# A change to a kernel

A Trainium2 kernel in Tile. Each change is traced through the code before it is run; then its result is given, and at the end why.

## The inputs

From the reference program:

~~~python
D_MODEL = 1024
BATCH = 1
SEQ = 128
DEPTH = 1
DEC_BATCH = 1
DEC_SEQ = 1024
PAST_LEN = 128
GRID_W = 64
NH_M = 4
DH_M = D_MODEL // NH_M
D_MLSTM = NH_M * DH_M
CHUNK = 64
N_Q = 8
N_KV = 2
G_Q = N_Q // N_KV
DH_A = 128
D_ATT_Q = N_Q * DH_A
D_ATT_KV = N_KV * DH_A
N_FREQ = DH_A // 4
ROPE_BASE = 10000.0
D_FF = 4 * D_MODEL
Q_BLOCK = 128
EPS = 1e-6
ALPHA = (2 * DEPTH) ** 0.25
BETA = (8 * DEPTH) ** -0.25
SPLITS = (D_MLSTM, D_MLSTM, D_MLSTM, D_MLSTM, 4 * NH_M, D_ATT_Q, D_ATT_KV, D_ATT_KV, D_MODEL, D_MODEL)
D_IN = sum(SPLITS)
kernel_name = 'hybrid_mlstm_gqa_dit_step'
_first_inputs = setup_inputs
_narrow_inputs = setup_inputs
~~~

The reference program's inputs, by name, type and shape:

~~~text
x_prompt: float32 [1, 128, 1024]
x_sample: float32 [1, 1024, 1024]
cache_k: float32 [1, 1, 128, 2, 128]
cache_v: float32 [1, 1, 128, 2, 128]
state_C: float32 [1, 1, 2, 4, 256, 256]
state_n: float32 [1, 1, 2, 4, 256]
state_m: float32 [1, 1, 2, 4]
c: float32 [1, 1024]
c_ctx: float32 [1024]
w_mod: float32 [1, 1024, 6144]
b_mod: float32 [1, 6144]
w_in: float32 [1, 1024, 7696]
b_gates: float32 [1, 16]
mlstm_norm_g: float32 [1, 1024]
q_norm_g: float32 [1, 128]
k_norm_g: float32 [1, 128]
w_bm: float32 [1, 1024, 1024]
w_ba: float32 [1, 1024, 1024]
w_out: float32 [1, 1024, 1024]
ln1_g: float32 [1, 1024]
ln1_b: float32 [1, 1024]
w_up: float32 [1, 1024, 4096]
w_down: float32 [1, 4096, 1024]
ln2_g: float32 [1, 1024]
ln2_b: float32 [1, 1024]
~~~

## The kernel

This version passes the check below. Parts that the changes do not touch are left out, as marked.

~~~python
from contextlib import ExitStack
import numpy as np
import concourse.bass as bass
import concourse.tile as tile
from concourse import mybir
from concourse._compat import with_exitstack
F32 = mybir.dt.float32
F32R = mybir.dt.float32r
AF = mybir.ActivationFunctionType
ALU = mybir.AluOpType
AX = mybir.AxisListType
D = 1024
KT = 8
NT = 9
NS = 8
TB = 384
NTB = 3
NFB = 16
SORD = (0, 1, 2, 6, 7, 8, 3, 4, 5)
NH = 4
DH = 256
DFF = 4096
EPS = 1e-6
ALPHA = 2.0 ** 0.25
NEG = -1e30
RESERVE = 26.0
PRIME = 8
QM, KM, VM, OM, GT, QA, KA, VA, GM, GA = 0, 1024, 2048, 3072, 4096, 4112, 5136, 5392, 5648, 6672
# ... lines 29 to 37 left out
):
    nc = tc.nc
    PSUM = bass.MemoryType.PSUM
    w_mod, w_in, w_bm, w_ba, w_out, w_up, w_down = (
        a[0] for a in (w_mod, w_in, w_bm, w_ba, w_out, w_up, w_down)
    )
    def pool(stack, name, bufs=1, **kw):
        return stack.enter_context(tc.tile_pool(name=name, bufs=bufs, reuse_waits="tile", **kw))
    def f(ap):
        return ap.bitcast(F32)
    cst = pool(ctx, "cst")
    tp = pool(ctx, "tp", 6)
    wp = pool(ctx, "wp", 4)
    rp = pool(ctx, "rp", 2)
    dr = pool(ctx, "dr", 1, space=bass.MemoryType.DRAM)
    def load(out, in_):
        nc.sync.dma_start(out=out, in_=in_)
    def store(out, in_):
        nc.sync.dma_start(out=out, in_=in_)
    def split(hi, lo, src):
        nc.scalar.activation(out=hi, in_=src, func=AF.Copy)
        nc.vector.tensor_tensor(out=lo, in0=src, in1=f(hi), op=ALU.subtract)
    def mm3(out, terms, start=True, stop=True):
        n = len(terms)
        for i, ((ah, al), (bh, bl)) in enumerate(terms):
            nc.tensor.matmul(out, lhsT=ah, rhs=bh, start=start and i == 0, stop=False)
            nc.tensor.matmul(out, lhsT=ah, rhs=bl, start=False, stop=False)
            nc.tensor.matmul(out, lhsT=al, rhs=bh, start=False, stop=stop and i == n - 1)
    def mm3g(out, terms, step, cost):
        n = len(terms)
        for i in range(0, n, step):
            mm3(out, terms[i:i + step], i == 0, i + step >= n)
            yield cost * step * 3
    def wslot(views, shape, wpool=None, tag="w"):
        raw = rp.tile([128, 1024], F32, tag="raw", name="raw")
        rv = raw[:].rearrange("p (k n) -> p k n", n=shape)
        for c0, ap in views:
            load(rv[:, :, c0:c0 + ap.shape[2]], ap)
        wpool = wpool or wp
        hi = wpool.tile([128, 1024], F32R, tag=tag + "h", name="wh")
        lo = wpool.tile([128, 1024], F32R, tag=tag + "l", name="wl")
        split(hi[:], lo[:], raw[:])
        return hi[:].rearrange("p (k n) -> p k n", n=shape), lo[:].rearrange("p (k n) -> p k n", n=shape)
    def kview(w):
        return w.rearrange("(k p) n -> p k n", p=128)
    def w_token(w, cols):
        v = kview(w)
        slots = []
        for q in range(4):
            views, c0 = [], 0
            for a, n in cols:
                views.append((c0, v[:, 2 * q:2 * q + 2, a:a + n]))
                c0 += n
            slots.append(wslot(views, 512))
        return [(slots[k // 2][0][:, k % 2, :], slots[k // 2][1][:, k % 2, :]) for k in range(KT)]
    def w_pair(w, a):
        v = kview(w)
        slots = [wslot([(0, v[:, 4 * q:4 * q + 4, a:a + 256])], 256) for q in range(2)]
        return [[(slots[k // 4][0][:, k % 4, 128 * m:128 * m + 128],
                  slots[k // 4][1][:, k % 4, 128 * m:128 * m + 128]) for k in range(KT)] for m in range(2)]
    def t_alloc():
        hi = tp.tile([128, KT, TB], F32R, tag="t", name="th")
        lo = tp.tile([128, KT, TB], F32R, tag="t", name="tl")
        return hi, lo
    def t_cols(t, k, s):
        o = (s % 3) * 128
        return t[0][:, k, o:o + 128], t[1][:, k, o:o + 128]
    ident = cst.tile([128, 128], F32, name="ident")
    sel = cst.tile([128, 2], F32, name="sel")
    mask = cst.tile([128, 2, 128], F32, name="mask")
    modT = cst.tile([128, 48, 2], F32, name="modT")
    sc1p = cst.tile([128, 8, 2], F32, name="sc1p")
    sc2p = cst.tile([128, 8, 2], F32, name="sc2p")
    bmT = cst.tile([128, 48], F32, name="bmT")
    silu = cst.tile([128, KT, 32], F32, name="silu")
    mgn = cst.tile([128, 24], F32, name="mgn")
    mg = mgn[:, 0:8]
    gq = cst.tile([128, 128], F32, name="gq")
    gk = cst.tile([128, 128], F32, name="gk")
    tmA = cst.tile([128, NT, 4, 4], F32, name="tmA")
    tmW = cst.tile([128, NT, 2, 4], F32, name="tmW")
    dec = cst.tile([128, 2, 4, NT], F32, name="dec")
    mhalf = cst.tile([128, 4], F32, name="mhalf")
    nc.gpsimd.memset(mhalf[:], -0.5)
    gmod = dr.tile([2, 2, 1024], F32, name="gmod")
    def mod_finish(n, ps, mmt, psx, tagx, brow, half=None):
# ... lines 124 to 127 left out
        if n // 2 in (2, 5):
            row = psx.tile([128, 512], F32, tag=tagx, name="modrow")
# ... lines 130 to 132 left out
        else:
            nb = w // 128
            b0 = a // 128
            mt = psx.tile([128, 4, 2], F32, tag=tagx, name="modt")
# ... lines 137 to 142 left out
    def xrow(s):
        return x_sample[0, 128 * s:128 * s + 128, :] if s < NS else x_prompt[0]
# ... lines 145 to 148 left out
    fmp = pool(stf, "fmp", 3, side="right")
# ... lines 150 to 152 left out
    def gtile(shape=(128, 512)):
        return psg.tile(list(shape), F32, tag="g", name="g")
    def ttile(shape):
        return ps1.tile(list(shape), F32, tag="t", bufs=1, name="pt")
    def modulate(dst, s, srct, scp, sh0, tt):
        g = 0 if s < NS else 1
        for b in range(2):
# ... lines 160 to 172 left out
    def ctile(shape):
        tag, bufs = (("kv", 2), ("t", 1), ("kv", 2))[rot[0] % 3]
        rot[0] += 1
        return ps1.tile(list(shape), F32, tag=tag, bufs=bufs, name="pc")
    kvd = [[dr.tile([128, 514], F32, name=f"kvd{h}_{s}") for s in range(NT)] for h in range(NH)]
    qd = [[dr.tile([128, 2, TB], F32, name=f"qd{h}_{b}") for b in range(NTB)] for h in range(NH)]
    hmd = [[dr.tile([128, 2, 128], F32, name=f"hmd{h}_{s}") for s in range(NT)] for h in range(NH)]
    ud = dr.tile([2, 2, 4, 1152], F32, name="ud")
    dd = dr.tile([2, 4, NT], F32, name="dd")
    qTd = [[dr.tile([128, 4, 128], F32, name=f"qTd{j}_{s}") for s in range(NT)] for j in range(2)]
    kTd = [dr.tile([128, 2, 128], F32, name=f"kTd{s}") for s in range(NT)]
    vd = [dr.tile([128, 256], F32, name=f"vd{s}") for s in range(NT)]
    gad = {nm: [[dr.tile([128, 2, TB], F32, name=f"{nm}{p}_{b}") for b in range(NTB)] for p in range(4)]
           for nm in ("om", "gm", "ga")}
    pad = [[dr.tile([128, 2, TB], F32, name=f"pa{p}_{b}") for b in range(NTB)] for p in range(4)]
    y0d = [dr.tile([128, D], F32, name=f"y0d{s}") for s in range(3)]
    x1d = [dr.tile([128, D], F32, name=f"x1d{s}") for s in range(NT)]
    bsd = [[dr.tile([128, 2, 258], F32, name=f"bs{h}_{s}") for s in range(NS)] for h in range(NH)]
    C512, C384 = 0.2135, 0.16
    def proj_kv(h):
        w = w_token(w_in, [(KM + 256 * h, 256), (VM + 256 * h, 256)])
        yield 0
        for s in range(NT):
            g = gtile()
            yield from mm3g(g[:], [(t_cols(hT[s // 3], k, s), w[k]) for k in range(KT)], 2, C512)
            kv = stgs[-1].tile([128, 514], F32, tag="kv", name="kvs")
            nc.vector.tensor_copy(out=kv[:, 0:512], in_=g[:])
            nc.gpsimd.memset(kv[:, 512:513], 1.0)
            nc.gpsimd.memset(kv[:, 513:514], 0.0)
            store(kvd[h][s][:], kv[:])
    def proj_pair(a, dst):
        w = w_pair(w_in, a)
        yield 0
        for b in range(NTB):
            for m in range(2):
                g = gtile()
                yield from mm3g(g[:, 0:TB], [(w[m][k], (hT[b][0][:, k, :], hT[b][1][:, k, :])) for k in range(KT)], 2, C384)
                st = fmp.tile([128, TB], F32, tag="fm", name="fm")
                nc.vector.tensor_copy(out=st[:], in_=g[:, 0:TB])
                store(dst[b][:, m, :], st[:])
    def mod_late(n, half):
        a = 512 * n + 256 * half
        ps = gtile((128, 256))
        for q in range(2):
            raw = rp.tile([128, 1024], F32, tag="raw", name="raw")
            rv = raw[:].rearrange("p (k n) -> p k n", n=256)
            load(rv, wm[:, 4 * q:4 * q + 4, a:a + 256])
            for k in range(4):
                nc.tensor.matmul(ps[32 * k:32 * k + 32, :], lhsT=silu[:, 4 * q + k, :], rhs=rv[:, k, :], start=q == 0, stop=q == 1)
            yield 0.5
        brow = None
        if n // 2 in (2, 5):
            brow = stgs[-1].tile([128, 514], F32, tag="kv", name="brow")[0:2, 0:256]
            load(brow, b_mod[0, a:a + 256].partition_broadcast(2))
        mmt = stgs[-1].tile([128, 514], F32, tag="kv", name="mmt")[:, 0:256]
        nc.vector.tensor_copy(out=mmt, in_=ps[:])
        yield 0
        yield 0
        mod_finish(n, None, mmt, ps1, "t", brow, half)
    def run(gen):
        for _ in gen:
            pass
    hT = [t_alloc() for _ in range(NTB)]
    gw = ctx.enter_context(ExitStack())
    gwp = pool(gw, "gwp", 1)
    wgr = gwp.tile([128, KT, 16], F32, name="wgr")
    wgh = gwp.tile([128, KT, 4, 32], F32R, name="wgh")
    wgl = gwp.tile([128, KT, 4, 32], F32R, name="wgl")
    IG = gwp.tile([36, 1152], F32, name="IG")
    FF = gwp.tile([36, 1152], F32, name="FF")
    bg = gwp.tile([128, 1], F32, name="bg")
    m0 = gwp.tile([36, 1], F32, name="m0")
# ... lines 245 to 248 left out
    def gate_mm(g, b, ks, start, stop):
        mm3(g[:, 0:TB], [((wgh[:, k, :, :].rearrange("p g r -> p (g r)"), wgl[:, k, :, :].rearrange("p g r -> p (g r)")),
                          (hT[b][0][:, k, :], hT[b][1][:, k, :])) for k in ks], start, stop)
    with ExitStack() as s0:
        p0 = pool(s0, "p0", 1)
        cT = p0.tile([128, 2, KT], F32, name="cT")
        load(cT[:, 0, :], c.rearrange("b (p k) -> p (b k)", k=KT))
        load(cT[:, 1, :], c_ctx.rearrange("(p k) -> p k", k=KT))
        sg = p0.tile([128, 2, KT], F32, name="sg")
# ... lines 258 to 260 left out
        bml = p0.tile([72, 128], F32, name="bml")
        def mod_load(n, q):
            ch = p0.tile([128, 4, 512], F32, tag="ch", bufs=4, name="ch")
            load(ch[:], wm[:, 4 * q:4 * q + 4, 512 * n:512 * n + 512])
            return ch
        def mod_mm(n, chs):
            ps = ps1.tile([128, 512], F32, tag="kv", bufs=2, name="pm")
            for q in range(2):
                for k in range(4):
                    nc.tensor.matmul(ps[32 * k:32 * k + 32, :], lhsT=silu[:, 4 * q + k, :], rhs=chs[q][:, k, :],
                                     start=q == 0, stop=q == 1)
            mmt = p0.tile([128, 4, 128], F32, tag="hf", bufs=2, name="mmt")[:].rearrange("p a b -> p (a b)")
            mod_finish(n, ps, mmt, ps1, "t", None)
# ... lines 274 to 281 left out
        for j, src in enumerate((0, 8, 4, 12)):
# ... lines 283 to 292 left out
        wz = p0.tile([128, D], F32, tag="xt", bufs=2, name="wz")[:].rearrange("p (k j r) -> p k j r", k=KT, j=4)
        nc.gpsimd.memset(wz, 0.0)
        for j, src in enumerate((0, 8, 4, 12)):
            nc.gpsimd.tensor_copy(out=wz[:, :, j, 0:4], in_=wgr[:, :, src:src + 4])
        split(wgh[:], wgl[:], wz)
        xT = p0.tile([128, 4, 1152], F32, name="xT")
        for s in range(NT):
            g = 0 if s < NS else 1
            o = (s % 3) * 128
            if s % 2:
                xt = p0.tile([128, D], F32, tag="xt", bufs=2, name="xt")
            else:
                xt = rp.tile([128, D], F32, tag="raw", name="xt")
# ... lines 306 to 310 left out
            hf = p0.tile([128, 4, 128], F32, tag="hf", bufs=2, name="hf")
# ... lines 312 to 325 left out
        go = ps1.tile([128, 2, 512], F32, tag="o", bufs=1, name="go")
        gs = ps1.tile([128, 512], F32, tag="s", bufs=1, name="gs")
# ... lines 328 to 334 left out
        for b in range(NTB):
            cuts = ((0, TB, 0),) if b < 2 else ((0, 256, 0), (256, TB, 1))
            for k in range(4, KT):
                hf = p0.tile([128, 4, 128], F32, tag="hf", bufs=2, name="hf")[:].rearrange("p a b -> p (a b)")
# ... lines 339 to 352 left out
    with ExitStack() as sg_:
        gp = pool(sg_, "gp", 1)
        T1 = gp.tile([36, 1152], F32, name="T1")
        BB = gp.tile([36, 1152], F32, name="BB")
        MM = gp.tile([36, 1152], F32, name="MM")
        MI = gp.tile([36, NT], F32, name="MI")
        K1 = gp.tile([128, 1152], F32, name="K1")
        K2 = gp.tile([64, 1152], F32, name="K2")
        UW = gp.tile([36, 2, 1152], F32, name="UW")
# ... lines 362 to 378 left out
        def cv(ap):
            return ap.rearrange("p (c t) -> p c t", t=128)
# ... lines 381 to 392 left out
        for d in range(2):
            store(o_m[0, 0, d].rearrange("(p o) -> p o", o=1), MM[32 * d:32 * d + 4, 1151:1152])
        def nat(dst, r, op):
            op(dst[r:r + 4, :], slice(0, 4), slice(0, 1152))
        def rows(src, dst, r0, op):
            op(dst[r0:r0 + 4], src[0:4, :])
            op(dst[r0 + 32:r0 + 36, 0:1024][:, ::-1], src[32:36, 0:1024])
            op(dst[r0 + 32:r0 + 36, 1024:1152][:, ::-1], src[32:36, 1024:1152])
        def ex(scale):
            return lambda o, i: nc.scalar.activation(out=o, in_=i, func=AF.Exp, scale=scale)
        nc.vector.tensor_tensor(out=cv(T1[:]), in0=cv(BB[:]), in1=MI[:].unsqueeze(2).to_broadcast([36, NT, 128]), op=ALU.add)
        rows(T1, UW[:, 1, :], 0, ex(1.0))
        decs = gp.tile([36, NT], F32, name="decs")
# ... lines 406 to 433 left out
    def mt(shape, tag, bufs=1, dt_=F32):
        return mp.tile(list(shape), dt_, tag=tag, bufs=bufs, name=tag)
    def load_kv(h, s):
        kv = mt([128, 514], "kvt", 2)
        load(kv[:], kvd[h][s][:])
        vh, vl = mt([128, 258], "vh", 2, F32R), mt([128, 258], "vl", 2, F32R)
        split(vh[:], vl[:], kv[:, 256:514])
        return kv, (vh, vl)
    def kv_update(kv, v, h, s, d):
        wk = mt([128, 256], "wk")
        nc.vector.tensor_scalar(wk[:], kv[:, 0:256], tmW[:, s, d, h:h + 1], None, ALU.mult)
        wh, wl = mt([128, 256], "wkh", 2, F32R), mt([128, 256], "wkl", 2, F32R)
        split(wh[:], wl[:], wk[:])
        out = []
        for m in range(2):
            ps = ps1.tile([128, 512], F32, tag="kv", bufs=2, name="kvp")
            sl = slice(128 * m, 128 * m + 128)
            mm3(ps[:, 0:258], [((wh[:, sl], wl[:, sl]), (v[0][:], v[1][:]))])
            out.append(ps)
        return out
    def load_state(dst, h, d):
        load(dst[:, :, 0:256], state_C[0, 0, d, h].rearrange("(k p) e -> p k e", p=128))
        nc.gpsimd.tensor_copy(out=dst[:, :, 256:257], in_=mgn[:, 8 + 8 * d + 2 * h:10 + 8 * d + 2 * h].unsqueeze(2))
        nc.gpsimd.memset(dst[:, :, 257:258], 0.0)
    def mlstm(h):
# ... lines 459 to 493 left out
        def finish_h(s, hs):
            pt = ttile([128, 2, 128])
            for m in range(2):
                nc.tensor.transpose(pt[:, m, :], hs[:, 128 * m:128 * m + 128], ident[:])
            ho = mt([128, 2, 128], "ho", 2)
            for m in range(2):
                nc.scalar.activation(out=ho[:, m, :], in_=pt[:, m, :], func=AF.Copy, scale=mg[:, 2 * h + m:2 * h + m + 1])
            store(hmd[h][s][:], ho[:])
# ... lines 502 to 504 left out
        for s in range(NT):
# ... lines 506 to 509 left out
            sp = ps1.tile([128, 512], F32, tag="s", bufs=1, name="sp")
# ... lines 511 to 516 left out
            if sample:
# ... lines 518 to 522 left out
                qh, ql = mt([128, 2, 2, 128], "qh", 1, F32R), mt([128, 2, 2, 128], "ql", 1, F32R)
                split(qh[:], ql[:], qw[:])
                sts = []
                for nm, src in (("f", fw), ("b", bw)):
                    th, tl = mt([128, 2, 258], "sth" + nm, 1, F32R), mt([128, 2, 258], "stl" + nm, 1, F32R)
                    split(th[:], tl[:], src[:])
                    sts.append((th, tl))
            yield 1
            if pend is not None:
                finish_h(*pend)
            if s + 1 < NT:
                nxt_in = first(s + 1)
                yield 1
            op = ps1.tile([128, 2, 512], F32, tag="o", bufs=1, name="op")
# ... lines 537 to 545 left out
            ha = mt([128, 256], "ha")
            nc.scalar.activation(out=ha[:], in_=op[:, 0, 0:256], func=AF.Copy, scale=r[:, 0:1])
            hs = mt([128, 256], "hs", 2)
            nc.vector.scalar_tensor_tensor(out=hs[:], in0=op[:, 1, 0:256], scalar=r[:, 1:2], in1=ha[:], op0=ALU.mult, op1=ALU.add)
# ... lines 550 to 556 left out
            if sample:
                if s < NS - 1:
                    ps = kv_update(kv, v, h, s, 0)
                    nxt = mt([128, 2, 258], "st", 3)
                    for m in range(2):
                        nc.vector.scalar_tensor_tensor(out=nxt[:, m, :], in0=fw[:, m, :], scalar=dec[:, 0, h, s:s + 1],
                                                       in1=ps[m][:, 0:258], op0=ALU.mult, op1=ALU.add)
                    fw = nxt
                    yield 1
            else:
                for d in range(2):
                    ps = kv_update(kv, v, h, s, d)
                    fin = mt([128, 2, 258], "st", 3)
                    for m in range(2):
                        nc.scalar.activation(out=fin[:, m, :], in_=ps[m][:, 0:258], func=AF.Copy)
                    store(o_C[0, 0, d, h].rearrange("(k p) e -> p k e", p=128), fin[:, :, 0:256])
                    nc.gpsimd.tensor_copy(out=mgn[:, 8 + 8 * d + 2 * h:10 + 8 * d + 2 * h], in_=fin[:, :, 256])
                    yield 1
            pend = (s, hs)
        if h == NH - 1:
            pt = ttile([16, 128])
            nc.tensor.transpose(pt[:], mgn[:, 8:24], ident[:])
            no = mt([16, 128], "no")
            nc.vector.tensor_copy(out=no[:], in_=pt[:])
            store(o_n[0, 0].rearrange("d h (k p) -> (d h k) p", p=128), no[:])
        finish_h(*pend)
        yield 1
    def qk_prep(ps, nh, gain, s, dst, cache_out=None):
        n = nh * 128
        xq = mt([128, 4, 128], "xq", 4)
        nc.scalar.activation(out=xq[:, 0:nh, :], in_=ps[:, 0:n], func=AF.Copy)
        xq = xq[:, 0:nh, :]
        ss = mt([128, 4], "qss", 2)
# ... lines 590 to 595 left out
        nc.vector.tensor_tensor(out=xq, in0=xq, in1=gain[:].unsqueeze(1).to_broadcast([128, nh, 128]), op=ALU.mult)
        if cache_out is not None:
            store(cache_out, xq)
        if s < NS:
            cs = mt([128, 2, 128], "cs", 2)
# ... lines 601 to 611 left out
        def fin():
            pt = ttile([128, 4, 128])
            for i in range(nh):
                nc.tensor.transpose(pt[:, i, :], xq[:, i, :], ident[:])
            qs = mt([128, 4, 128], "qs")
            nc.scalar.activation(out=qs[:, 0:nh, :], in_=pt[:, 0:nh, :], func=AF.Copy)
            store(dst, qs[:, 0:nh, :])
        return fin
    def tok_prep(cols, each):
        w = w_token(w_in, [(cols, 512)])
        yield 0
        fin = []
        for s in range(NT):
            g = gtile()
            gen = mm3g(g[:], [(t_cols(hT[s // 3], k, s), w[k]) for k in range(KT)], 2, C512)
            for i, t in enumerate(gen):
                yield t
                if i == 3 and len(fin) == 2:
                    fin.pop(0)()
            fin.append(each(g, s))
        late.extend(fin)
    def proj_q(j):
        yield from tok_prep(QA + 512 * j, lambda g, s: qk_prep(g, 4, gq, s, qTd[j][s][:]))
    def kva(g, s):
        va = mt([128, 256], "va", 1)
        nc.scalar.activation(out=va[:], in_=g[:, 256:512], func=AF.Copy)
        store(vd[s][:], va[:])
        if s == NS:
            store(o_cv[0, 0].rearrange("t h d -> t (h d)"), va[:])
        return qk_prep(g, 2, gk, s, kTd[s][:], o_ck[0, 0] if s == NS else None)
    FT, FP = 9 * 24 * C512, 6 * 24 * C384
    done = set()
    late = []
    def filler():
        mods = [mod_late(n, half) for n in range(4, 12) for half in range(2)]
        jobs = []
        for h in range(1, NH):
            jobs += [(proj_kv(h), 36), (proj_pair(QM + 256 * h, qd[h]), 24)]
            jobs += [(tok_prep(KA, kva), 36), (proj_q(0), 36), (proj_q(1), 36)][h - 1:h]
        for nm, a in (("om", OM), ("gm", GM), ("ga", GA)):
            jobs += [(proj_pair(a + 256 * p, gad[nm][p]), 24) for p in range(4)]
        for i, (j, n) in enumerate(jobs):
            if i == 0:
                next(j)
            md = None
            nx = jobs[i + 1][0] if i + 1 < len(jobs) else None
            for c, t in enumerate(j):
                if c == n - PRIME and nx is not None:
                    next(nx)
                if c in (5, 11) and late:
                    late.pop(0)()
                yield t
                if c == 8 and mods:
                    md = mods.pop(0)
                if c >= 8 and c % 2 and md is not None:
                    x = next(md, None)
                    if x is None:
                        md = None
                    else:
                        yield x
            while late and nx is None:
                late.pop(0)()
            done.add(i)
        for m in mods:
            yield from m
        nc.vector.tensor_scalar(sc2p[:], modT[:, 32:40, :], 1.0, None, ALU.add)
    fill = filler()
    left = [6 * FT + 15 * FP - RESERVE]
    def pull(t):
        while t > 0:
            x = next(fill, None)
            if x is None:
                return
            t -= x
            left[0] -= x
    units = NH * (7 + 1 + 9 * 4)
    for h in range(NH):
        while h and 3 * h - 2 not in done:
            pull(0.1)
        for _ in mlstm(h):
            pull(left[0] / max(units, 1))
            units -= 1
    st1.close()
    st2 = ctx.enter_context(ExitStack())
    ps2 = pool(st2, "ps2", 1, space=PSUM)
    ap_ = pool(st2, "ap", 1)
    haT = []
    def at(shape, tag, bufs=1, dt_=F32):
        return ap_.tile(list(shape), dt_, tag=tag, bufs=bufs, name=tag)
    def t2(shape):
        return psg.tile(list(shape), F32, tag="g", name="t2")
    KH = at([128, 2, 1152], "kh", 1, F32R)
    KL = at([128, 2, 1152], "kl", 1, F32R)
    VH = at([128, NT, 256], "vh", 1, F32R)
    VL = at([128, NT, 256], "vl", 1, F32R)
    def prologue():
        for g in range(2):
# ... lines 709 to 713 left out
            for j in range(2):
                sl = slice(512 * g, 512 * g + 512)
                split(KH[:, j, sl].rearrange("p (s t) -> p s t", t=128), KL[:, j, sl].rearrange("p (s t) -> p s t", t=128),
                      kv[:, :, j, :])
        ck = at([128, 1152], "pe", 2)
# ... lines 719 to 721 left out
        for j in range(2):
            nc.tensor.transpose(pt[:, j, :], ck[:, 128 * j:128 * j + 128], ident[:])
        split(KH[:, :, 1024:1152], KL[:, :, 1024:1152], pt[:])
        for g in range(3):
            vf = at([128, 1152], "pe", 2)
# ... lines 727 to 730 left out
            yield 3
            split(VH[:, 3 * g:3 * g + 3, :], VL[:, 3 * g:3 * g + 3, :], vv)
        pf = at([128, 1152], "pe", 2)
        load(pf[:, 0:256], kTd[NS][:].rearrange("p j t -> p (j t)"))
        load(pf[:, 256:512], vd[NS][:])
        yield 3
        pkv.extend([wp.tile([128, 1024], F32R, tag="wh", name="pkh"), wp.tile([128, 1024], F32R, tag="wl", name="pkl")])
        split(pkv[0][:, 0:512], pkv[1][:, 0:512], pf[:, 0:512])
    pkv = []
    def gsplit(hi, lo, src):
        nc.gpsimd.tensor_copy(out=hi, in_=src)
        nc.gpsimd.tensor_tensor(out=lo, in0=src, in1=f(hi), op=ALU.subtract)
    def haT_out(hq, c0, pv):
        done_, n = 0, pv.shape[1]
        while done_ < n:
            b, o = divmod(c0 + done_, TB)
            w = min(n - done_, TB - o)
            split(haT[b][0][:, hq, o:o + w], haT[b][1][:, hq, o:o + w], pv[:, done_:done_ + w])
            done_ += w
    def load_q(hq, s0, n):
        q = at([128, 2, 128], "qf", 2)
        for i in range(n):
            load(q[:, i, :], qTd[hq // 4][s0 + i][:, hq % 4, :])
        return q
    qblk, pblk, pexp = {}, {}, {}
    units = [(b, hq, i) for b in range(4) for hq in range(8) for i in range(2)]
    def att_s(u):
# ... lines 758 to 764 left out
        sa = ps2.tile([128, 2, 512], F32, tag="sa", bufs=2, name="sa")
        sb = ps2.tile([128, 512], F32, tag="sb", bufs=1, name="sb")
        for ch in (2, 0, 1):
            sl = slice(ch * TB, ch * TB + TB)
            out = sb[:, 0:TB] if ch == 2 else sa[:, ch, 0:TB]
            mm3(out, [((qh[:], ql[:]), (KH[:, j, sl], KL[:, j, sl]))])
        nm = at([128, 2], "nm", 3)
        rs = at([128, 2], "rs", 3)
        pe = at([128, 1152], "pe", 2)
        nc.vector.tensor_reduce(nm[:, 1:2], sb[:, 0:TB], AX.X, ALU.max, negate=True)
        nc.vector.tensor_reduce(nm[:, 0:1], sa[:, :, 0:TB], AX.XY, ALU.max, negate=True)
        nc.vector.tensor_tensor(out=nm[:, 0:1], in0=nm[:, 0:1], in1=nm[:, 1:2], op=ALU.min)
        nc.scalar.activation(out=pe[:, 768:1152], in_=sb[:, 0:TB], func=AF.Exp, bias=nm[:, 0:1], accum_out=rs[:, 1:2])
        nc.scalar.activation(out=pe[:, 0:768].rearrange("p (c n) -> p c n", n=TB), in_=sa[:, :, 0:TB], func=AF.Exp,
                             bias=nm[:, 0:1], accum_out=rs[:, 0:1])
        nc.vector.tensor_tensor(out=rs[:, 0:1], in0=rs[:, 0:1], in1=rs[:, 1:2], op=ALU.add)
        nc.vector.reciprocal(out=rs[:, 0:1], in_=rs[:, 0:1])
        nc.gpsimd.tensor_scalar(pe[:], pe[:], rs[:, 0:1], 1.0, ALU.mult, ALU.mult)
        pexp[u] = pe
    def att_t(u, g):
        b, hq, i = units[u]
        if i == 0:
            pblk[u // 2, g] = (at([128, 3, 256], "ph", 6, F32R), at([128, 3, 256], "pl", 6, F32R))
        hi, lo = pblk[u // 2, g]
        pt = t2([128, 3, 128])
        for k in range(3):
            kt = 3 * g + k
            nc.tensor.transpose(pt[:, k, :], pexp[u][:, kt * 128:kt * 128 + 128], ident[:])
        split(hi[:, :, i * 128:i * 128 + 128], lo[:, :, i * 128:i * 128 + 128], pt[:])
    def att_v(n):
        b, hq, _ = units[2 * n]
        j = hq // 4
        pv = ps2.tile([128, 512], F32, tag="v", bufs=1, name="pv")
        for kt in range(NT):
            hi, lo = pblk[n, kt // 3]
            sl = slice(128 * j, 128 * j + 128)
            mm3(pv[:, 0:256], [((VH[:, kt, sl], VL[:, kt, sl]), (hi[:, kt % 3, :], lo[:, kt % 3, :]))], kt == 0, kt == NT - 1)
            yield
        haT_out(hq, 256 * b, pv[:, 0:256])
        yield
    def att_prompt(j):
        raw = rp.tile([128, 1024], F32, tag="raw", name="pq")
        qf, pe = raw[:, 0:512], raw[:, 512:1024]
        load(qf, qTd[j][NS][:].rearrange("p h t -> p (h t)"))
        qh = wp.tile([128, 1024], F32R, tag="wh", name="pqh")[:, 0:512]
        ql = wp.tile([128, 1024], F32R, tag="wl", name="pql")[:, 0:512]
        gsplit(qh, ql, qf)
        yield
        sp = t2([128, 4, 128])
        for i in range(4):
            sl = slice(128 * i, 128 * i + 128)
            mm3(sp[:, i, :], [((qh[:, sl], ql[:, sl]), (pkv[0][:, 128 * j:128 * j + 128], pkv[1][:, 128 * j:128 * j + 128]))])
        nm = at([128, 4], "pnm", 2)
        rs = at([128, 4], "prs", 2)
        nc.vector.tensor_reduce(nm[:], sp[:], AX.X, ALU.max, negate=True)
        for i in range(4):
            nc.scalar.activation(out=pe[:, 128 * i:128 * i + 128], in_=sp[:, i, :], func=AF.Exp, bias=nm[:, i:i + 1],
# ... lines 822 to 829 left out
        hi, lo = pkv[0][:, 512:1024], pkv[1][:, 512:1024]
# ... lines 831 to 837 left out
    def prompt_all():
        for j in range(2):
            yield from att_prompt(j)
    def step(gen, n):
        for _ in range(n):
            if gen is not None:
                next(gen, None)
# ... lines 845 to 851 left out
    haT.extend(t_alloc() for _ in range(NTB))
    pr = prompt_all()
    NU = len(units)
# ... lines 855 to 881 left out
    def dt_(shape, tag, bufs=1, ty=F32):
        return dp.tile(list(shape), ty, tag=tag, bufs=bufs, name=tag)
    def g3t(shape=(128, 512)):
        return ps3.tile(list(shape), F32, tag="g", name="g3")
    def t3(shape):
        return ps3t.tile(list(shape), F32, tag="t", name="t3")
    def resident(w, feature, qs=range(8)):
        v = kview(w)
        out = []
        for q in qs:
            wpl = wp if q < 4 else xw
            if feature:
                p, half = q // 2, q % 2
                out.append(wslot([(0, v[:, 4 * half:4 * half + 4, 256 * p:256 * p + 256])], 256, wpl))
            else:
                half, kq = q // 4, q % 4
                out.append(wslot([(0, v[:, 2 * kq:2 * kq + 2, 512 * half:512 * half + 512])], 512, wpl))
        return out
    def feat(ws, m, k):
        hi, lo = ws[2 * (m // 2) + k // 4]
        c0 = 128 * (m % 2)
        return hi[:, k % 4, c0:c0 + 128], lo[:, k % 4, c0:c0 + 128]
    def make_hmo(b, t, hs=range(NH)):
        for h in hs:
            om = dt_([128, 2, TB], "m", 8)
            hm = dt_([128, 2, TB], "m", 8)
            load(om[:], gad["om"][h][b][:])
            for i in range(3):
                load(hm[:, :, 128 * i:128 * i + 128], hmd[h][3 * b + i][:])
            nc.scalar.activation(out=om[:], in_=om[:], func=AF.Sigmoid)
            nc.vector.tensor_tensor(out=om[:], in0=om[:], in1=hm[:], op=ALU.mult)
            split(t[0][:, 2 * h:2 * h + 2, :], t[1][:, 2 * h:2 * h + 2, :], om[:])
    def x_alloc():
        return (t2x.tile([128, KT, TB], F32R, tag="x", name="xh"), t2x.tile([128, KT, TB], F32R, tag="x", name="xl"))
# ... lines 916 to 932 left out
    for b in range(NTB):
        mg_ = mrg[b]
        for p in range(4):
# ... lines 936 to 946 left out
            if b + 1 < NTB:
                make_hmo(b + 1, hmo[b + 1], (p,))
    def ln_stats(st, mk):
        mv = mk([128, 2], "bmv", 2)
        nc.vector.bn_aggr(out=mv[:], in_=st[:].rearrange("p a b -> p (a b)"))
        rs = mk([128, 1], "brs", 2)
        nc.gpsimd.tensor_scalar(rs[:], mv[:, 1:2], EPS, None, ALU.add)
        nc.gpsimd.tensor_tensor(out=rs[:], in0=rs[:], in1=mhalf[:, 0:1], op=ALU.pow)
        return mv, rs
    def layer_norm(y, mk, gain, bias):
        st = mk([128, 2, 6], "bst", 2)
        for i in range(2):
            nc.vector.bn_stats(out=st[:, i, :], in_=y[:, 512 * i:512 * i + 512])
        mv, rs = ln_stats(st, mk)
        nc.vector.scalar_tensor_tensor(out=y, in0=y, scalar=mv[:, 0:1], in1=gain, op0=ALU.subtract, op1=ALU.mult)
        nc.vector.scalar_tensor_tensor(out=y, in0=y, scalar=rs[:], in1=bias, op0=ALU.mult, op1=ALU.add)
    x1s = {}
    def modulate2(s, tt=None):
        if s // 3 not in h2T:
            h2T[s // 3] = t_alloc()
        hf = dt_([128, KT, 128], "m", 8)
        modulate(hf, s, x1s[s], sc2p, 24, tt or t3)
        o = (s % 3) * 128
        split(h2T[s // 3][0][:, :, o:o + 128], h2T[s // 3][1][:, :, o:o + 128], hf[:])
# ... lines 971 to 1025 left out
    def residual(mk, acc_s, s, g2):
        nc.vector.tensor_tensor(out=acc_s, in0=acc_s, in1=g2, op=ALU.mult)
        for half in range(2):
            cs = slice(512 * half, 512 * half + 512)
            x1 = mk([128, 512], "x1", 2)
            load(x1[:], x1d[s][:, cs])
            nc.vector.scalar_tensor_tensor(out=acc_s[:, cs], in0=x1[:], scalar=ALPHA, in1=acc_s[:, cs], op0=ALU.mult, op1=ALU.add)
    def finish(mk, acc_s, s, l2, nmu, rs, centred, n):
        out = y_sample[0, 128 * s:128 * s + 128, :] if s < NS else y_prompt[0]
        w = D // n
        for i in range(n):
            cs = slice(w * i, w * i + w)
            y = acc_s[:, cs]
            if not centred:
                nc.scalar.activation(out=y, in_=y, func=AF.Identity, bias=nmu[:])
            nc.vector.scalar_tensor_tensor(out=y, in0=y, scalar=rs[:], in1=l2[0][:, cs], op0=ALU.mult, op1=ALU.mult)
            nc.vector.tensor_tensor(out=y, in0=y, in1=l2[1][:, cs], op=ALU.add)
            store(out[:, cs], y)
    def stats_dve(mk, st):
        mv, rs = ln_stats(st, mk)
        nmu = mk([128, 1], "nmu", 2)
        nc.vector.tensor_scalar(nmu[:], mv[:, 0:1], -1.0, None, ALU.mult)
        return nmu, rs, False
    def stats_act(mk, y, jk):
        sm, nmu, ss, rs = (mk([128, 1], nm, n) for nm, n in (("sm", 1), ("nmu", 2), ("sq", 1), ("brs", 2)))
        nc.scalar.activation(out=jk, in_=y, func=AF.Copy, accum_out=sm[:])
        nc.gpsimd.tensor_scalar(nmu[:], sm[:], -1.0 / D, None, ALU.mult)
        nc.scalar.activation(out=y, in_=y, func=AF.Identity, bias=nmu[:])
        nc.scalar.activation(out=jk, in_=y, func=AF.Square, accum_out=ss[:])
        nc.gpsimd.tensor_scalar(rs[:], ss[:], 1.0 / D, EPS, ALU.mult, ALU.add)
        nc.gpsimd.tensor_tensor(out=rs[:], in0=rs[:], in1=mhalf[:, 0:1], op=ALU.pow)
        return nmu, rs, True
    def down_w(fbs):
        return [wslot([(0, wdv[:, 2 * fb + m:2 * fb + m + 1, :])], 1024) for fb in fbs for m in range(2)]
    def down(mk, acc, toks, fbs, parts, ws, g2, l2, late):
# ... lines 1061 to 1064 left out
        for n, (i, s) in enumerate(toks):
# ... lines 1066 to 1070 left out
            for half in range(2):
                cs = slice(512 * half, 512 * half + 512)
                g = psd.tile([128, 512], F32, tag="d", bufs=4, name="d4")
# ... lines 1074 to 1092 left out
    def load_l2(l2):
        load(l2[0], ln2_g[0].partition_broadcast(128))
        load(l2[1], ln2_b[0].partition_broadcast(128))
    s4a = ctx.enter_context(ExitStack())
    fa = pool(s4a, "fa", 1)
    def fat(shape, tag, bufs=1, ty=F32):
        return (fs if tag in "rx" else fa).tile(list(shape), ty, tag=tag, bufs=bufs, name=tag)
    def up_plain(fb, each):
# ... lines 1101 to 1103 left out
        for m in range(2):
            g = ps4.tile([128, 512], F32, tag="u", name="u4")
# ... lines 1106 to 1113 left out
    def last_mod():
        if late_:
            modulate2(late_.pop())
# ... lines 1117 to 1120 left out
    dacc = [[psa.tile([128, 512], F32, tag=f"a{i}{h}", name=f"pa{i}{h}") for h in range(2)] for i in range(3)]
    T0 = (0, 1, 2)
    def down_bank(fb, a, ws, each):
        for i in range(3):
            ts_ = slice(128 * i, 128 * i + 128)
            for half in range(2):
                cs = slice(512 * half, 512 * half + 512)
                mm3(dacc[i][half][:], [((a[0][:, m, ts_], a[1][:, m, ts_]), (w[0][:, 0, cs], w[1][:, 0, cs]))
                                       for m, w in enumerate(ws)], fb == 0, fb == NFB - 1)
            if each:
                each(i)
    nxt = up_plain(1, lambda: None)
    modulate2(SORD[-1], lambda shape: ps4.tile(list(shape), F32, tag="u", name="u4"))
# ... lines 1134 to 1136 left out
    for nm in ("s2", "s3", "a22"):
        acts[nm] = tuple(tf.tile([128, 4, TB], F32R, tag=nm + e, name="tf" + nm + e) for e in "hl")
    s4t = ctx.enter_context(ExitStack())
    tt4 = pool(s4t, "tt4", 1, side="right")
    forms = act_forms(lambda shape, tag: tt4.tile(list(shape), F32, tag=tag, name=tag))
    def some_forms():
        next(forms, None)
    for fb in range(NFB - 2):
        down_bank(fb, a, down_w([fb]), None)
        a, nxt = nxt, up_plain(fb + 2, some_forms)
    for _ in forms:
# ... lines 1148 to 1151 left out
    def fft(shape, tag, bufs=1, ty=F32):
        return (fs if tag in "rx" else ff).tile(list(shape), ty, tag=tag, bufs=bufs, name=tag)
# ... lines 1154 to 1156 left out
    ORDER = ("a11", "a22", "a12", "s2", "s1", "s3", "s4")
    BANK = "xyxpzpz"
    uf = tp.tile([128, 6, 512], F32R, tag="t", name="uf")
    ab = tp.tile([128, 4, 768], F32R, tag="t", name="ab")
    cnt = [0]
    def up_forms(fb):
        raw = []
        for kh in range(2):
            t = rp.tile([128, 1024], F32, tag="raw", name="raw") if fb else fft([128, 1024], "raw", 2)
# ... lines 1166 to 1168 left out
        a11, a21 = raw[0][:, :, 0:128], raw[0][:, :, 128:256]
        a12, a22 = raw[1][:, :, 0:128], raw[1][:, :, 128:256]
        tmp = [wp.tile([128, 1024], F32R, tag="w" + e, name="wt" + e)[:] for e in "hl"]
        tmp = [f(t[:, 512 * i:512 * i + 512]).rearrange("p (k n) -> p k n", n=128) for t in tmp for i in range(2)]
        def comb(i, x, y, op):
            nc.gpsimd.tensor_tensor(out=tmp[i], in0=x, in1=y, op=op)
            return tmp[i]
        def form(src):
            j = cnt[0] % 3
            cnt[0] += 1
            hi, lo = (uf[:, j + 3 * e, :].rearrange("p (k n) -> p k n", n=128) for e in range(2))
            split(hi, lo, src)
            return hi, lo
        s1 = comb(0, a21, a22, ALU.add)
        s2 = comb(1, s1, a11, ALU.subtract)
# ... lines 1184 to 1188 left out
        s3 = comb(2, a11, a21, ALU.subtract)
        yield form(s3)
        s4 = comb(3, a12, s2, ALU.subtract)
        yield form(s4)
    def up_begin(fb):
        gen = up_forms(fb)
        return gen, [next(gen) for _ in range(3)]
    y0 = [fft([128, D], "y0", 3) for _ in T0]
    def out0_bank(s):
        for half in range(2):
            cs = slice(512 * half, 512 * half + 512)
            nc.vector.tensor_tensor(out=y0[s][:, cs], in0=dacc[s][half][:], in1=g2a[:, cs], op=ALU.mult)
        store(y0d[s][:], y0[s][:])
    def out0(s):
        y = ft([128, D], "g2")
        load(y[:], y0d[s][:])
        st = ft([128, 2, 6], "bst", 2)
        def halves(src, fn):
            for half in range(2):
                cs = slice(512 * half, 512 * half + 512)
                t = ft([128, 512], "x1", 2)
                load(t[:], src[:, cs] if src is x1d[s] else src[0, cs].partition_broadcast(128))
                fn(y[:, cs], t[:], half)
        def first(yc, t, half):
            nc.vector.scalar_tensor_tensor(out=yc, in0=t, scalar=ALPHA, in1=yc, op0=ALU.mult, op1=ALU.add)
            nc.vector.bn_stats(out=st[:, half, :], in_=yc)
# ... lines 1215 to 1227 left out
    aa = [fp.tile([128, 2, 768], F32R, tag="aa" + e, name="aa" + e) for e in "hl"]
    aa = ((aa[0][:], aa[1][:]), (ab[:, 0:2, :], ab[:, 2:4, :]))
    def ft(shape, tag, bufs=1, ty=F32):
        return (fs if tag in ("r", "x", "u1", "u2") else ar).tile(list(shape), ty, tag=tag, bufs=bufs, name=tag)
    def half_out(a, m, b, src):
        r = ft([128, TB], "r", 2)[:]
        nc.scalar.activation(out=r, in_=src, func=AF.Relu)
        nc.scalar.activation(out=r, in_=r, func=AF.Square)
        sl = slice(b * TB, b * TB + TB)
        split(a[0][:, m, sl], a[1][:, m, sl], r)
    def up_halves(pre, a, each):
        gen, w = pre
        bank, u = {}, {}
        def tmp(nm):
            u[nm] = ft([128, 512], "x", 2)[:, 0:TB] if nm in "vw" else ft([128, TB], nm)[:]
            return u[nm]
        def tsum(out, x, y):
            nc.vector.tensor_tensor(out=out, in0=x, in1=y, op=ALU.add)
        for j, nm in enumerate(ORDER):
            fresh = BANK[j] not in bank
            if fresh:
                bank[BANK[j]] = (psd.tile([128, 512], F32, tag=BANK[j], name="p" + BANK[j]) if BANK[j] in "pz" else
                                 ps4.tile([128, 512], F32, tag="u", name="u4"))
# ... lines 1251 to 1277 left out
    LATE = (8, 3)
# ... lines 1279 to 1282 left out
    acc = ar.tile([128, 6, D], F32, name="acc")
    for fb in range(NFB - 2):
        nxt = up_halves(pre, aa[(fb + 1) % 2], lambda: None)
# ... lines 1286 to 1294 left out
    def some1():
        if todo:
            i, s = todo.pop(0)
            residual(ft, acc[:, i, :], s, g2s[:])
    nxt = up_halves(pre, aa[1], some1)
    l2 = tp.tile([128, 3, D], F32, tag="t", name="l2")
# ... lines 1301 to 1304 left out
_INS = ['x_prompt', 'x_sample', 'cache_k', 'cache_v', 'state_C', 'state_n', 'state_m', 'c', 'c_ctx',
        'w_mod', 'b_mod', 'w_in', 'b_gates', 'mlstm_norm_g', 'q_norm_g', 'k_norm_g', 'w_bm', 'w_ba', 'w_out',
        'ln1_g', 'ln1_b', 'w_up', 'w_down', 'ln2_g', 'ln2_b']
_OUTS = [((1, 128, 1024), 'float32'), ((1, 1024, 1024), 'float32'), ((1, 1, 128, 2, 128), 'float32'),
# ... lines 1309 to 1328 left out
def kernel(**inputs):
# ... lines 1330 to 1335 left out
    for name, a in [(k, inputs[k]) for k in _INS] + _constants():
        a = np.ascontiguousarray(a)
        arrays[f"in_{name}_dram"] = a
        args.append(nc.dram_tensor(f"in_{name}_dram", a.shape, _mybir.dt.from_np(a.dtype), kind="ExternalInput").ap())
    for i, (shape, dtype) in enumerate(_OUTS):
        dt = _mybir.dt.from_np(np.dtype(dtype))
        args.append(nc.dram_tensor(f"out_{i}_dram", shape, dt, kind="ExternalOutput").ap())
# ... lines 1343 to 1347 left out
~~~

## The check

Each version is built for the chip and then run in the instruction-level simulator with its race detector on. The run must end, and the outputs must be finite and agree with the reference within bounds. A version can fail by a data race, a semaphore race, a deadlock, NaN or inf, wrong values, a read of memory that it has not written, or a refusal by the build. The simulator fills memory that was never written with NaN and refuses most reads of bytes that still belong to an earlier tile. Tile gives a tile its slot at its first write; tiles of one tag take their slots in the order in which the code first writes them, while other ready work may be reordered; a deadlock over slots is found when the kernel is built.

## Change 1, to the kernel above

~~~diff
--- before.py
+++ after.py
@@ -642,14 +642,15 @@
     FT, FP = 9 * 24 * C512, 6 * 24 * C384
     done = set()
     late = []
+    gpairs = [(a + 256 * p, gad[nm][p]) for nm, a in (("om", OM), ("gm", GM), ("ga", GA)) for p in range(4)]
+    NPL, RES = 5, 12.0
     def filler():
         mods = [mod_late(n, half) for n in range(4, 12) for half in range(2)]
         jobs = []
         for h in range(1, NH):
             jobs += [(proj_kv(h), 36), (proj_pair(QM + 256 * h, qd[h]), 24)]
             jobs += [(tok_prep(KA, kva), 36), (proj_q(0), 36), (proj_q(1), 36)][h - 1:h]
-        for nm, a in (("om", OM), ("gm", GM), ("ga", GA)):
-            jobs += [(proj_pair(a + 256 * p, gad[nm][p]), 24) for p in range(4)]
+        jobs += [(proj_pair(a, dst), 24) for a, dst in gpairs[:NPL]]
         for i, (j, n) in enumerate(jobs):
             if i == 0:
                 next(j)
@@ -661,7 +662,7 @@
                 if c in (5, 11) and late:
                     late.pop(0)()
                 yield t
-                if c == 8 and mods:
+                if c in (8, 20) and mods and md is None:
                     md = mods.pop(0)
                 if c >= 8 and c % 2 and md is not None:
                     x = next(md, None)
@@ -676,7 +677,7 @@
             yield from m
         nc.vector.tensor_scalar(sc2p[:], modT[:, 32:40, :], 1.0, None, ALU.add)
     fill = filler()
-    left = [6 * FT + 15 * FP - RESERVE]
+    left = [6 * FT + (3 + NPL) * FP - RES]
     def pull(t):
         while t > 0:
             x = next(fill, None)
@@ -692,6 +693,151 @@
             pull(left[0] / max(units, 1))
             units -= 1
     st1.close()
+    sts_ = ctx.enter_context(ExitStack())
+    psS = pool(sts_, "psS", 2, space=PSUM)
+    sp_ = pool(sts_, "sp", 1)
+    tS = {nm: tuple(sp_.tile([128, 4, TB], F32R, name="tS" + nm + e) for e in "hl") for nm in ("s1", "s2", "s3", "a22")}
+    tS["a11"] = tuple(t[:, 0:4, :] for t in hT[1])
+    tS["a12"] = tuple(t[:, 4:8, :] for t in hT[1])
+    tS["s4"] = tuple(t[:, 4:8, :] for t in hT[2])
+    ufS = sp_.tile([128, 6, 512], F32R, name="ufS")
+    cntS = [0]
+    def sft(nm, w=TB):
+        return sp_.tile([128, w], F32, tag=nm, name="S" + nm)
+    def t_formsS():
+        src = {"a11": tS["a11"], "b12": tuple(t[:, 0:4, :] for t in hT[2]), "a12": tS["a12"], "s4": tS["s4"]}
+        for k in range(4):
+            full = []
+            for nm, t in src.items():
+                d = sft("f" + nm)
+                nc.vector.tensor_tensor(out=d[:], in0=f(t[0][:, k, :]), in1=f(t[1][:, k, :]), op=ALU.add)
+                full.append(d)
+                yield
+            b11, b12, b21, b22 = full
+            t3 = sft("ft3")
+            for dst, x, y, nm in ((t3, b22, b12, "s3"), (b11, b12, b11, "s1"), (b22, b22, b11, "s2"), (b21, b21, b22, "a22")):
+                nc.vector.tensor_tensor(out=dst[:], in0=x[:], in1=y[:], op=ALU.subtract)
+                split(tS[nm][0][:, k, :], tS[nm][1][:, k, :], dst[:])
+                yield
+    wiv = kview(w_in)
+    def prepS(a):
+        raws, slots = [], []
+        for q in range(2):
+            raw = rp.tile([128, 1024], F32, tag="raw", name="raw")
+            rv = raw[:].rearrange("p (k n) -> p k n", n=256)
+            load(rv, wiv[:, 4 * q:4 * q + 4, a:a + 256])
+            hi = wp.tile([128, 1024], F32R, tag="wh", name="wh")
+            lo = wp.tile([128, 1024], F32R, tag="wl", name="wl")
+            split(hi[:], lo[:], raw[:])
+            raws.append(rv)
+            slots.append(tuple(t[:].rearrange("p (k n) -> p k n", n=256) for t in (hi, lo)))
+        return raws, slots
+    def combS(raws):
+        a11, a21 = raws[0][:, :, 0:128], raws[0][:, :, 128:256]
+        a12, a22 = raws[1][:, :, 0:128], raws[1][:, :, 128:256]
+        c = {}
+        for nm, x, y, op in (("s1", a21, a22, ALU.add), ("s2", "s1", a11, ALU.subtract), ("s3", a11, a21, ALU.subtract),
+                             ("s4", a12, "s2", ALU.subtract)):
+            t = sft("c" + nm, 512)[:].rearrange("p (k n) -> p k n", n=128)
+            nc.gpsimd.tensor_tensor(out=t, in0=c[x] if isinstance(x, str) else x, in1=c[y] if isinstance(y, str) else y, op=op)
+            c[nm] = t
+        return c
+    def plainS(slots, dst):
+        for m in range(2):
+            g = gtile()
+            w = [tuple(t[:, k % 4, 128 * m:128 * m + 128] for t in slots[k // 4]) for k in range(KT)]
+            yield from mm3g(g[:, 0:TB], [(w[k], (hT[0][0][:, k, :], hT[0][1][:, k, :])) for k in range(KT)], 2, C384)
+            st = fmp.tile([128, TB], F32, tag="fm", name="fm")
+            nc.scalar.activation(out=st[:], in_=g[:, 0:TB], func=AF.Copy)
+            store(dst[0][:, m, :], st[:])
+    def formS(src):
+        j = cntS[0] % 3
+        cntS[0] += 1
+        hi, lo = (ufS[:, j + 3 * e, :].rearrange("p (k n) -> p k n", n=128) for e in range(2))
+        split(hi, lo, src)
+        return hi, lo
+    def begin_forms(c):
+        return {nm: formS(c[nm]) for nm in ("s2", "s1", "s3")}
+    def halvesS(slots, c, w, dst, each):
+        w["a11"] = tuple(t[:, :, 0:128] for t in slots[0])
+        w["a12"] = tuple(t[:, :, 0:128] for t in slots[1])
+        w["a22"] = tuple(t[:, :, 128:256] for t in slots[1])
+        bank, u = {}, {}
+        def out(m, b):
+            st = fmp.tile([128, TB], F32, tag="fm", name="fm")
+            u["out"] = (st, dst[1 + b][:, m, :])
+            return st[:]
+        def done_out():
+            store(u["out"][1], u["out"][0][:])
+        def tsum(o, x, y):
+            nc.vector.tensor_tensor(out=o, in0=x, in1=y, op=ALU.add)
+            return o
+        for j, nm in enumerate(("a11", "a22", "a12", "s2", "s1", "s3", "s4")):
+            b = "xyxpzpz"[j]
+            fresh = b not in bank
+            if fresh:
+                bank[b] = psS.tile([128, 512], F32, tag=b if b in "pz" else "u", bufs=1 if b in "pz" else 2, name="S" + b)
+            o = bank[b][:, 0:TB]
+            (wh, wl), (bh, bl) = w[nm], tS[nm]
+            for k in range(4):
+                for i, (x, y) in enumerate(((wh, bh), (wh, bl), (wl, bh))):
+                    nc.tensor.matmul(o, lhsT=x[:, k, :], rhs=y[:, k, :], start=fresh and k == 0 and i == 0,
+                                     stop=k == 3 and i == 2, skip_group_check=True)
+            if j in (0, 1, 4):
+                t = u[j] = sft("uwwwv"[j])[:]
+                nc.scalar.activation(out=t, in_=o, func=AF.Copy)
+            elif j == 2:
+                nc.scalar.activation(out=out(0, 0), in_=o, func=AF.Copy)
+                done_out()
+            elif j == 3:
+                u[3] = tsum(sft("u2")[:], u[0], o)
+                w["s4"] = formS(c["s4"])
+            elif j == 5:
+                tsum(u[0], u[0], o)
+                tsum(out(1, 1), u[0], u[4])
+                done_out()
+                tsum(out(1, 0), u[0], u[1])
+                done_out()
+            else:
+                tsum(out(0, 1), u[3], o)
+                done_out()
+            each(j)
+    spairs = gpairs[NPL:11]
+    n = len(spairs)
+    preps = [prepS(spairs[0][0])]
+    comb = combS(preps[0][0])
+    fw_ = begin_forms(comb)
+    build = t_formsS()
+    def building(gen):
+        for _ in gen:
+            next(build, None)
+            next(build, None)
+    building(fill)
+    preps.append(prepS(spairs[1][0]))
+    for i in range(2):
+        building(plainS(preps[i][1], spairs[i][1]))
+    run(build)
+    for i in range(n):
+        nxt = {}
+        def each(j):
+            if j == 3:
+                if i + 1 < n:
+                    nxt["c"] = combS(preps[i + 1][0])
+            elif j == 5 and i + 2 < n:
+                preps.append(prepS(spairs[i + 2][0]))
+            elif j == 5 and i + 2 == n:
+                nxt["fill"] = proj_pair(*gpairs[11])
+            elif j == 6 and i + 1 < n:
+                nxt["w"] = begin_forms(nxt["c"])
+        halvesS(preps[i][1], comb, fw_, spairs[i][1], each)
+        if "fill" in nxt:
+            fill = nxt["fill"]
+            next(fill)
+        if i + 1 < n:
+            comb, fw_ = nxt["c"], nxt["w"]
+            if i:
+                run(plainS(preps[i + 1][1], spairs[i + 1][1]))
+    sts_.close()
     st2 = ctx.enter_context(ExitStack())
     ps2 = pool(st2, "ps2", 1, space=PSUM)
     ap_ = pool(st2, "ap", 1)
~~~

### Trace

1. The hunks in order.
   - `gpairs`, `NPL, RES = 5, 12.0`: a list of 12 gate pairs.
   - The `filler` jobs: 12 gate `proj_pair` jobs become 5.
   - `if c in (8, 20) and mods and md is None`: two start points per job for `mod_late`, whose results go to `modT` and `gmod`.
   - `left`: a new pacing budget.
   - The new stage after `st1.close()`: PSUM pool `psS` (tags u×2, p, z), SBUF pool `sp_`, tags `raw`, `wh`, `wl`, `fm`, and seven products per pair from `hT[1]`, `hT[2]`. `spairs = gpairs[5:11]`, and `gpairs[11]` becomes a new `fill`.

2. Algebra of the new stage. `raws[0]` holds k 0–3 and `raws[1]` holds k 4–7. Columns 0:128 are m=0, so a11, a21, a12, a22 are named correctly. On the token side b11 and b21 are the halves of `hT[1]`, and b12 and b22 those of `hT[2]`. The loop forms T3=b22−b12, T1=b12−b11, T2=b22−T1, and b21−T2 for "a22". `t3` reads b22 before it is overwritten.
   - Bank x gives P1, then P1+P2, which is c11 in `dst[1][:, 0, :]`.
   - `u[3]`=P1+P6. `u[0]`+(P6+P7)=U3.
   - U3+P5 goes to (1,1), U3+P4' to (1,0), and `u[3]`+(P5+P3) to (0,1).

   All four match the Winograd form with the sign of the fourth product flipped.

3. Do the shared banks keep partial sums? Bank x takes `start` only on the first matmul of j=0. The j=2 matmuls use start=False on the same tile, with nothing else in that bank. The Trainium skill's page on PSUM says a matmul without `first_mm` adds where the bit is set, that `last_mm` has no effect, and that a synchronised read in mid-group is allowed. Tile orders the ScalarE copy against the next matmul.

4. Ring `ufS`. First pair: s2→0, s1→1, s3→2, then s4→0 at j=3, after the s2 matmuls are issued. Second pair: s2→1, s1→2, s3→0, s4→1. Third: 2, 0, 1, 2. s4 always replaces s2 of its own pair, and the next `begin_forms` runs at j=6, after the s4 matmuls. No form is overwritten early.

5. Slots. `preps[0]` holds 2 of 4 `wh` and 2 of 4 `wl`. Its two `raw` tiles are last read by `combS`, before `building(fill)`. `preps[1]` takes the other two after the fill. At i=0, j=3 `combS(preps[1])` reads raws that still exist. At j=5 `prepS(spairs[2][0])` needs two `wh`. Those of `preps[0]` have their last reads in a11, a22 and a12 (j=0..2), and `plainS(preps[0])` came earlier. For i≥1, `plainS(preps[i+1])` runs before the next halves. At i=5 there are no further preps. No cycle shows.

6. SBUF space. `sp_`: eight tS tiles of 6144 = 49152, `ufS` 12288, five f-tags 7680, four c-tags 8192, u/w/v/u2 6144: 83456. `tp` 73728, `wp` 32768, `rp` 8192, `fmp` 4608, `cst` 5560. The sum is 208312 against about 208 KiB. Pools on left-out lines and padding cannot be added, so a refusal stays possible but is not shown. For PSUM, `psS` takes 4 banks; `psg`'s count is left out.

7. The `filler` condition. `mod_late` yields 0.5, 0.5, 0, 0, and on the fifth `next` runs `mod_finish` and ends. It is advanced only at odd c. Started at c=8, it steps at 9, 11, 13, 15 and ends at 17, where `x is None` sets `md = None`. At c=20 `md` is therefore None and a second one is popped. Its five steps are 21, 23, 25, 27, 29. Does every job reach c=29?

8. Job lengths. `proj_kv` and `tok_prep` yield 9×4=36, so c reaches 35 and the second mod ends. `proj_pair` yields 3×2×4=24 after the primed `yield 0`, so c reaches 23. There the second mod gets only c=21 and c=23, the two 0.5 yields. Its matmuls are issued, but the copy `nc.vector.tensor_copy(out=mmt, in_=ps[:])` and `mod_finish` are not.

9. Does a later line finish it? The next job begins with `md = None`, which drops the generator. The closing `for m in mods: yield from m` covers only those still in the list, and this one was popped. Nothing else holds it.

10. Which ones are lost? The list is (4,0),(4,1),(5,0),…,(11,1), 16 entries. Job 0 (kv) takes indices 0, 1. Job 1 (pair) takes 2, 3 and drops 3, which is (5,1). Job 2 takes 4, 5; job 3 takes 6, 7. Job 4 (pair) takes 8, 9 and drops 9, which is (8,1). Jobs 5 and 6 take 10–13. Job 7 (pair) takes 14, 15 and drops 15, which is (11,1). The remaining pairs find `mods` empty. Indices 3 and 15 have `n // 2` of 2 and 5, so quarters of the gate rows in `gmod` stay unwritten. Index 9 covers a=4352..4607, which is columns 34 and 35 of `modT`.

11. First read of a hole. `filler` ends with `nc.vector.tensor_scalar(sc2p[:], modT[:, 32:40, :], 1.0, None, ALU.add)`, which includes columns 34 and 35. `mod_finish` is partly left out, but the only printed late producer for them is the dropped call; the early calls precede n=4. `modT` sits in `cst`, whose pool never gives the bytes to another tile, so they hold the fill value NaN rather than an earlier tile's data. `sc2p` becomes NaN there, then `modulate(hf, s, x1s[s], sc2p, 24, ...)` carries it into the MLP. The gate-row holes in `gmod` would bring NaN into the residual as well.

12. Weighing. The loss depends only on trace-time counts, so it holds on every schedule. The products, ring and slots of the new stage hold up. A space refusal would come earlier, but cannot be shown. An unwritten-read report is the near alternative name for the same fault. The forecast is failure, met first as NaN out of the unwritten `modT` columns at `sc2p`.

Verdict before the run: it produces NaN or inf (chance of passing: 4 in 100).

### Result

The version read memory that it had not written, or went out of bounds.

~~~text
RuntimeError: Attempt to read data for sbuf tensor modT_72 (id: 9) accessed memory that's partially uninitialized
~~~

## Trying a fix

Steps 8 to 11 found this fault: the read of partially uninitialized `modT_72` is of `modT`, whose columns 34 and 35 the dropped generator (8,1) never fills. A repair must let every popped generator finish, so the second start must fit the job's length.

~~~diff
--- before.py
+++ after.py
@@ -663,5 +663,5 @@
                     late.pop(0)()
                 yield t
-                if c in (8, 20) and mods and md is None:
+                if c in (8, n - 16) and mods and md is None:
                     md = mods.pop(0)
                 if c >= 8 and c % 2 and md is not None:
~~~

Jobs of 36 still start at 8 and 20 and finish at 29; jobs of 24 start only at 8 and finish at 17. The first nine jobs take 15 generators and the first gate pair takes the sixteenth, so `modT` and `gmod` fill before `st1.close()`. The failing version already built, so space fits. A slot deadlock from the shifted starts or a race in the new stage remains possible, but the algebra and rings recount correctly. Chance of passing: 86 in 100.

The patched version passed the check.

The run confirms that the patched version builds and passes; it was not run on a chip. The patch cures the fault, giving up only the second modulation in 24-step jobs. "so the second start must fit the job's length" is too strong: carrying an unfinished `md` into the next job would be another place to mend, not tested. "before `st1.close()`" rests in part on left-out lines of `mlstm`, so it is likely.

## Why change 1 failed

A generator does its work only as far as it is advanced, and one that was popped and then dropped is finished by nothing: `for m in mods` covers only those still in the list. The kernel before the change popped only at 8, so each modulation ended at 17, inside even the shortest job.

The rule that refuses the read is the simulator's; the missing writes come from the code. On a chip (not run) those columns would hold stale bytes used as scales, so results would be harmed, and a quarter of the columns of each of the two gates in `gmod` would also go unwritten.

The trace in hindsight. The cause in the trace was right, but the predicted form was not: it forecast NaN, and the simulator refused the read. Steps 7 to 10 decided it, and they hold on a recount.

Step 11 is false in "`sc2p` becomes NaN there": the run stops at a read of `modT`, so no NaN is passed on, neither to the MLP nor, through `gmod`, to the residual. Step 12 is false in "met first as NaN"; its "near alternative" is what happened.

Step 11 rested partly on `mod_finish`, which is partly left out. Steps 2 to 6 are borne out by the patched version, which passed with the same new stage; space, left open in step 6, was no obstacle.

To carry over. When work is interleaved by stepping generators at fixed loop indices, count the advances each needs against the shortest job that hosts it, and check what happens to one still unfinished when that job ends.
